# Transformer block: state-space mixer, windowed attention and feed-forward

A Trainium2 kernel in Tile, and a series of changes to it. Each change is traced through the code, then its result is given.

The kernel projects the normalised input into state-space inputs, then runs an attention phase, a mixing phase and a feed-forward phase, with most matmul operands split into a high and a low F32R part. In `att_phase`, 128 steps (four blocks of 32; four steps per head) each issue `scores` and `transp` work, and every fourth a `pv_head`, in the sequence given by `ORDER`, while `Unit.advance` spreads the generators `hT_unit`, `qk_unit`, `v_unit` and `ssm_unit` over windows of steps. The tensor engine accumulates in PSUM tiles of the tags `pf`, `pj`, `pt` and `sc`, and the scalar and vector engines evacuate them into SBUF tiles. The scheduler derives all semaphores from tile accesses, and a tile waits at its first write until a slot of its tag is free. With `PINA` set, the tensor-engine instructions of this phase also keep program order.

## The inputs

The reference program's inputs, by name, type and shape:

~~~text
x: float32 [1, 2048, 1024]
norm_mix_g: float32 [1, 1024]
w_in: float32 [1, 1024, 2048]
ssm_lam_re: float32 [1, 32, 64]
ssm_lam_im: float32 [1, 32, 64]
ssm_log_dt: float32 [1, 32]
ssm_b_re: float32 [1, 32, 64, 16]
ssm_b_im: float32 [1, 32, 64, 16]
ssm_c_re: float32 [1, 32, 16, 64]
ssm_c_im: float32 [1, 32, 16, 64]
ssm_d: float32 [1, 32, 16]
ssm_w_glu: float32 [1, 512, 512]
ssm_b_glu: float32 [1, 512]
attn_rel_bias: float32 [1, 8, 257]
norm_ssm_out_g: float32 [1, 512]
norm_att_out_g: float32 [1, 512]
w_out: float32 [1, 1024, 1024]
norm_ffn_g: float32 [1, 1024]
w_gate: float32 [1, 1024, 2816]
w_up: float32 [1, 1024, 2816]
w_down: float32 [1, 2816, 1024]
norm_final_g: float32 [1024]
~~~

## The kernel

This version passes the check below. Parts that the changes do not touch are left out, as marked.

~~~python
import math
from contextlib import ExitStack
import concourse.bass as bass
import concourse.tile as tile
from concourse import mybir
from concourse.masks import make_identity
F32 = mybir.dt.float32
F32R = mybir.dt.float32r
I32 = mybir.dt.int32
AF = mybir.ActivationFunctionType
ALU = mybir.AluOpType
AX = mybir.AxisListType
P = 128
SEQ, D = 2048, 1024
KT = D // P
DS = 512
NG, CH, NS = 32, 16, 64
NPR = NG // 2
L = 8
NC = SEQ // L
GB, GP = 4, 2
H, HD = 8, 64
SB = 512
NSB = SEQ // SB
FF = 2816
NF = FF // P
HALF = 1024
EPS = 1e-6
LAG = 1
HTS = 9, 5
SW = 15
CUT = -5, -1, 3, 7, 13, 18, 23
ORDER = "sfpt"
PINA = True
X1B = 6
MAGIC = 12582912.0
class Ordered:
    def __init__(self, tc):
        self.tc = tc
    def matmul(self, *a, **b):
        return self.tc.keep_in_program_order(self.tc.nc.tensor.matmul(*a, **b))
    def transpose(self, *a, **b):
        return self.tc.keep_in_program_order(self.tc.nc.tensor.transpose(*a, **b))
class K:
    def __init__(self, tc, io):
        self.tc, self.nc, self.io = tc, tc.nc, io
        self.n = 0
        self.te = Ordered(tc)
        self.ta = self.te if PINA else tc.nc.tensor
    def t(self, pool, tag, shape, dt=F32, **kw):
        self.n += 1
        return pool.tile(list(shape), dt, tag=tag, name=f"{tag}_{self.n}", **kw)
def f32(ap):
    return ap.bitcast(F32)
def newton(k, pool, ps, n, w):
    V = k.nc.vector
    v, f, y, o = (k.t(pool, t, [P, w]) for t in ("nv", "nf", "ny", "no"))
    V.tensor_scalar(v[:], ps, 1.0 / n, EPS, op0=ALU.mult, op1=ALU.add)
    V.tensor_copy(f[:], v[:].bitcast(I32))
    V.tensor_scalar(f[:], f[:], -0.5, 1597463007.0, op0=ALU.mult, op1=ALU.add)
    V.tensor_copy(y[:].bitcast(I32), f[:])
    V.tensor_scalar(v[:], v[:], -0.5, None, op0=ALU.mult)
    for a, b in ((y, o), (o, y), (y, o)):
        V.tensor_tensor(f[:], a[:], a[:], op=ALU.mult)
        V.tensor_tensor(f[:], f[:], v[:], op=ALU.mult)
        V.scalar_tensor_tensor(b[:], f[:], 1.5, a[:], op0=ALU.add, op1=ALU.mult)
    return o
def tok_sums(k, te, ps, c, sq):
    for i in range(4):
        te.matmul(ps[:, c + i : c + i + 1], sq[:, i * P : (i + 1) * P], k.ones[:], start=True, stop=True)
def spread(k, te, pb, o, c):
    for i in range(4):
        te.matmul(pb[:, i * P : (i + 1) * P], o[:, c + i : c + i + 1].to_broadcast([P, P]), k.ident[:], start=True, stop=True)
def rstd_steps(k, te, psum, pool, tag, sq, n, out):
    nt = out.shape[-1] // P
    ps = k.t(psum, *tag)
    for i in range(nt):
        te.matmul(ps[:, i : i + 1], sq[:, i * P : (i + 1) * P], k.ones[:], start=True, stop=True)
    o = newton(k, pool, ps[:, :nt], n, nt)
    yield
    pb = k.t(psum, *tag)
    for i in range(nt):
        te.matmul(pb[:, i * P : (i + 1) * P], o[:, i : i + 1].to_broadcast([P, P]), k.ident[:], start=True, stop=True)
    k.nc.scalar.copy(out, pb[:, : nt * P])
    yield
def mm3(te, out, whi, wlo, xhi, xlo, first, last):
    te.matmul(out, whi, xhi, start=first, stop=False)
    te.matmul(out, whi, xlo, start=False, stop=False)
    te.matmul(out, wlo, xhi, start=False, stop=last)
def split(k, hi, lo, raw, lo_eng=None):
    nc = k.nc
    nc.scalar.copy(hi, raw)
    (lo_eng or nc.gpsimd).tensor_tensor(lo, raw, f32(hi), op=ALU.subtract)
def ssm_prologue(k, ident, psum, S):
    tc, nc, io = k.tc, k.nc, k.io
    V = nc.vector
    with tc.tile_pool(name="pro", bufs=1) as p:
        p2 = p
        lr, li, ld = (k.t(p, n, [P, NPR]) for n in ("lr", "li", "ld"))
        nc.sync.dma_start(lr[:], io["lam_re"])
        nc.sync.dma_start(li[:], io["lam_im"])
        nc.sync.dma_start(ld[:], io["log_dt"])
        br, bi, cr, ci = (k.t(p, n, [P, NPR, CH]) for n in ("br", "bi", "cr", "ci"))
        nc.sync.dma_start(br[:], io["b_re"])
        nc.sync.dma_start(bi[:], io["b_im"])
        nc.sync.dma_start(cr[:], io["c_re"])
        nc.sync.dma_start(ci[:], io["c_im"])
        ddt = k.t(p, "ddt", [CH, NG])
        nc.sync.dma_start(ddt[:], io["ssm_d"])
        cnt = [0]
        def sm(dt=F32):
            cnt[0] += 1
            return k.t(p, f"s{cnt[0]}", [P, NPR], dt)
        def ts(in0, s1, s2=None, op0=ALU.mult, op1=ALU.add):
            o = sm()
            if s2 is None:
                V.tensor_scalar(o[:], in0[:], s1, None, op0=op0)
            else:
                V.tensor_scalar(o[:], in0[:], s1, s2, op0=op0, op1=op1)
            return o
        def tt(a, b, op):
            o = sm()
            V.tensor_tensor(o[:], a[:], b[:], op=op)
            return o
        def stt(a, s, b, op0, op1):
            o = sm()
            V.scalar_tensor_tensor(o[:], a[:], s, b[:], op0=op0, op1=op1)
            return o
        def rnd(a, s):
            m = ts(a, s, MAGIC, ALU.mult, ALU.add)
            return ts(m, MAGIC, None, ALU.subtract)
        def poly(r, cs):
            o = ts(r, cs[0], cs[1])
            for c in cs[2:]:
                o = tt(o, r, ALU.mult)
                o = ts(o, c, None, ALU.add)
            return o
        def pow2(kk):
            f = ts(kk, 127.0, 8388608.0, ALU.add, ALU.mult)
            i = sm(I32)
            V.tensor_copy(i[:], f[:])
            return i
        def exp_(x):
            x = ts(x, -104.0, 89.0, ALU.max, ALU.min)
            kk = rnd(x, 1.4426950408889634)
            r = stt(kk, -0.693359375, x, ALU.mult, ALU.add)
            r = stt(kk, 2.12194440e-4, r, ALU.mult, ALU.add)
            e = poly(r, [1 / 5040, 1 / 720, 1 / 120, 1 / 24, 1 / 6, 0.5, 1.0, 1.0])
            k1 = ts(kk, -100.0, 100.0, ALU.max, ALU.min)
            k2 = tt(kk, k1, ALU.subtract)
            a, b = pow2(k1), pow2(k2)
            o = sm()
            V.tensor_tensor(o[:], e[:], f32(a[:]), op=ALU.mult)
            o2 = sm()
            V.tensor_tensor(o2[:], o[:], f32(b[:]), op=ALU.mult)
            return o2
        dt = exp_(ld)
        zr, zi = tt(lr, dt, ALU.mult), tt(li, dt, ALU.mult)
        er = exp_(zr)
        kk = rnd(zi, 2.0 / math.pi)
        r = stt(kk, -1.5703125, zi, ALU.mult, ALU.add)
        r = stt(kk, -4.837512969970703125e-4, r, ALU.mult, ALU.add)
        r = stt(kk, -7.54978995489188216e-8, r, ALU.mult, ALU.add)
        r2 = tt(r, r, ALU.mult)
        sp = poly(r2, [2.7557319e-6, -1.9841270e-4, 8.3333333e-3, -1.6666667e-1])
        sp = tt(sp, r2, ALU.mult)
        sn = stt(sp, 1.0, r, ALU.mult, ALU.mult)
        sn = tt(sn, r, ALU.add)
        cp = poly(r2, [-2.7557319e-7, 2.4801587e-5, -1.3888889e-3, 4.1666667e-2])
        cp = tt(cp, r2, ALU.mult)
        cp = tt(cp, r2, ALU.mult)
        cs = stt(r2, -0.5, cp, ALU.mult, ALU.add)
        cs = ts(cs, 1.0, None, ALU.add)
        k4 = rnd(kk, 0.25)
        m = stt(k4, -4.0, kk, ALU.mult, ALU.add)
        m2 = tt(m, m, ALU.mult)
        cm = ts(m2, -1.0, 7.0, ALU.mult, ALU.add)
        cm = tt(cm, m2, ALU.mult)
        cm = ts(cm, -1.0 / 6.0, 1.0, ALU.mult, ALU.add)
# ... lines 180 to 190 left out
        fi = tt(tt(tt(ai, lr, ALU.mult), tt(a1, li, ALU.mult), ALU.subtract), rden, ALU.mult)
        def cmul(our, oui, xr, xi, yr, yi, shape, eng=V, neg_im=False):
            t1, t2 = k.t(p2, "cm1", [P, 1152], bufs=2), k.t(p2, "cm2", [P, 1152], bufs=2)
            n = 1
            for s in shape:
                n *= s
            def v(tl):
                a = tl[:, :n]
                if len(shape) == 3:
                    return a.rearrange("p (a b c) -> p a b c", a=shape[0], b=shape[1])
                return a.rearrange("p (a b) -> p a b", a=shape[0])
# ... lines 202 to 209 left out
        def bc(a, n):
            return a.unsqueeze(2).to_broadcast([P, NPR, n])
# ... lines 212 to 217 left out
        def extend(tr, ti, base, n):
            def b(a):
                return a[:, :, base : base + 1].to_broadcast([P, NPR, n])
            o = 1 if tr.shape[2] == 9 else 0
            cmul(tr[:, :, base + 1 : base + 1 + n], ti[:, :, base + 1 : base + 1 + n],
                 tr[:, :, o : o + n], ti[:, :, o : o + n], b(tr), b(ti), [NPR, n])
# ... lines 224 to 238 left out
        def pw(t_, a, b):
            return t_[:, :, a:b].unsqueeze(3).to_broadcast([P, NPR, b - a, CH])
        def ch(t_, n):
            return t_[:].unsqueeze(2).to_broadcast([P, NPR, n, CH])
# ... lines 243 to 270 left out
        for b_ in range(4):
# ... lines 272 to 276 left out
            for g0 in (0, 4):
                ps = k.t(psum, "pp", [P, 4, P])
                for g in range(4):
                    nc.tensor.matmul(ps[:CH, g, :], bb[:, 8 * b_ + g0 + g, :], vg[:, g0 + g, : 8 * CH], start=True, stop=True)
                nc.scalar.copy(kt[:, g0 : g0 + 4, 1, :], ps[:CH])
            V.tensor_tensor(kt[:, :, 1, :CH], kt[:, :, 1, :CH], dm[:, gs], op=ALU.add)
            nc.sync.dma_start(S["kt"][:, gs].rearrange("c g m -> c (g m)"), kt[:].rearrange("c g a m -> c (g a m)"))
def u_phase(k, ident, S):
    tc, nc, io = k.tc, k.nc, k.io
    with ExitStack() as cx:
        p1 = cx.enter_context(tc.tile_pool(name="u1", bufs=1))
        p2 = cx.enter_context(tc.tile_pool(name="u2", bufs=2))
        p3 = cx.enter_context(tc.tile_pool(name="u3", bufs=4))
        psum = cx.enter_context(tc.tile_pool(name="ups", bufs=6, space=bass.MemoryType.PSUM))
        psum2 = cx.enter_context(tc.tile_pool(name="ups2", bufs=2, space=bass.MemoryType.PSUM))
# ... lines 292 to 294 left out
        X, ST = {}, {}
# ... lines 296 to 314 left out
                    nc.gpsimd.tensor_tensor(acc[:], acc[:], sq[:], op=ALU.add)
                if each:
                    each(q)
            ST[b] = acc
        def mm(b, f, ps, q):
            fs = slice(f * P, (f + 1) * P)
            mm3(te, ps[:], wh[:, q, fs], wl[:, q, fs], X[b][q][0][:], X[b][q][1][:], q == 0, q == KT - 1)
        def sums(b):
            ps = k.t(psum, "ps", [P, 512])
            tok_sums(k, te, ps, 0, ST[b])
            ST[b] = newton(k, p2, ps[:, :4], D, 4)
        def spread_(b):
            ps = k.t(psum, "ps", [P, 512])
            spread(k, te, ps, ST[b], 0)
            nc.scalar.copy(rsn[:, 2 * b : 2 * b + 2, :], ps[:].rearrange("p (j c) -> p j c", j=2))
        def evac(b, f, ps):
            us = k.t(p2, "us", [P, 2, NC])
            nc.vector.tensor_tensor(us[:], ps[:].rearrange("p (j c) -> p j c", j=2), rsn[:, 2 * b : 2 * b + 2, :], op=ALU.mult)
            nc.sync.dma_start(S["u"][f * P : (f + 1) * P, 2 * b : 2 * b + 2, :], us[:])
        def group(b, f):
            ps = k.t(psum, "ps", [P, 512])
            for q in range(KT):
                mm(b, f, ps, q)
            return ps
        pss = [k.t(psum, "ps", [P, 512]) for _ in range(4)]
        def first(q):
            for f in range(4):
                mm(0, f, pss[f], q)
        prep(0, first)
        sums(0)
        for b in range(1, 4):
            prep(b)
            p0 = group(b, 0)
            if b == 1:
                spread_(0)
                for f in range(4):
                    evac(0, f, pss[f])
            sums(b)
            p1 = group(b, 1)
            spread_(b)
            evac(b, 0, p0)
            evac(b, 1, p1)
            for f in (2, 3):
                evac(b, f, group(b, f))
        ssm_prologue(k, ident, psum2, S)
def ssm_unit(k, p, psum, S, b, eng):
    nc = k.nc
    F = GB * CH
    U = k.t(p, "U", [P, GB, NC])
    for j in range(L):
        nc.sync.dma_start(U[j * CH : (j + 1) * CH], S["u"][b * F : (b + 1) * F, j, :].rearrange("(g c) t -> c g t", c=CH))
    gs = slice(GB * b, GB * b + GB)
    bst = k.t(p, "Bst", [P, GB, P])
    nc.sync.dma_start(bst[:].rearrange("p g m -> p (g m)"), S["bst"][b // 2][:, (b % 2) * GB * P : (b % 2 + 1) * GB * P])
    tm = k.t(p, "Tm", [P, GB, P])
    for i in range(L):
        nc.sync.dma_start(tm[i * CH : (i + 1) * CH], S["kt"][:, gs, P - CH * i : 2 * P - CH * i])
    vm = k.t(p, "Vm", [P, GB, P])
    nc.sync.dma_start(vm[:], S["v"].rearrange("q g c n m -> (c n) (q g) m")[:, gs, CH:])
    yield
    X = k.t(p, "X", [P, 2, GP, NC])
    for q in range(GP):
        ps = k.t(psum, "pj", [P, 2, NC], bufs=2)
        for g2 in range(2):
            k.ta.matmul(ps[:, g2, :], bst[:, 2 * q + g2, :], U[:, 2 * q + g2, :], start=True, stop=True)
        for g2 in range(2):
            for c in range(2):
                nc.scalar.copy(X[g2 * NS : (g2 + 1) * NS, c, q, :], ps[c * NS : (c + 1) * NS, g2, :])
        yield
    a8 = S["a8"]
    qs = slice(GP * b, GP * b + GP)
    X5 = X[:].rearrange("p r q (k s) -> p r q k s", s=16)
    def step(dst, src, ar, aw, n):
        t = k.t(p, "st1", [P, 2, GP, 16])
        t2 = k.t(p, "st2", [P, 2, GP, 16])
        eng.tensor_tensor(t[:, :, :, :n], src, ar, op=ALU.mult)
        eng.tensor_tensor(t2[:, :, :, :n], src[:, ::-1], aw, op=ALU.mult)
        eng.tensor_tensor(dst, dst, t[:, :, :, :n], op=ALU.add)
        eng.tensor_tensor(dst, dst, t2[:, :, :, :n], op=ALU.add)
    def cst(idx, sw, n):
        ar = a8[:, 0, qs, idx].unsqueeze(1).to_broadcast([P, 2, GP])
        ar = ar.unsqueeze(3).to_broadcast([P, 2, GP, n])
        aw = S[sw][:, :, qs].unsqueeze(3).to_broadcast([P, 2, GP, n])
        return ar, aw
    c1 = cst(0, "sw1", 16)
    for s in range(1, 16):
        step(X5[:, :, :, :, s], X5[:, :, :, :, s - 1], *c1, 16)
        yield
    c16 = cst(15, "sw16", 1)
    for kb in range(1, 16):
        step(X5[:, :, :, kb : kb + 1, 15], X5[:, :, :, kb - 1 : kb, 15], *c16, 1)
        yield
    for c in range(2):
        for e in range(2):
            t = k.t(p, "fx", [P, GP, 15, 15])
            E = X5[:, e, :, 0:15, 15].unsqueeze(3).to_broadcast([P, GP, 15, 15])
            pw = a8[:, c if e == 0 else 1 - c, qs, 0:15].unsqueeze(2).to_broadcast([P, GP, 15, 15])
            eng.tensor_tensor(t[:], E, pw, op=ALU.mult)
            eng.tensor_tensor(X5[:, c, :, 1:16, 0:15], X5[:, c, :, 1:16, 0:15], t[:],
                              op=ALU.subtract if e == 1 and c == 0 else ALU.add)
            yield
    XG = k.t(p, "XG", [P, GB, NC])
    XGv = XG[:].rearrange("p (q g) c -> p q g c", g=2)
    nc.gpsimd.memset(XG[:, :, 0:1], 0.0)
    for g2 in range(2):
        for c in range(2):
            nc.sync.dma_start(XGv[c * NS : (c + 1) * NS, :, g2, 1:], X[g2 * NS : (g2 + 1) * NS, c, :, : NC - 1])
    for _ in range(4):
        yield
    Y = k.t(p, "X", [P, GB, NC])
    for q in range(GP):
        ps = k.t(psum, "pj", [P, 2, NC], bufs=2)
        for g2 in range(2):
            g = 2 * q + g2
            k.ta.matmul(ps[:, g2, :], tm[:, g, :], U[:, g, :], start=True, stop=False)
            k.ta.matmul(ps[:, g2, :], vm[:, g, :], XG[:, g, :], start=False, stop=True)
        nc.scalar.copy(Y[:, 2 * q : 2 * q + 2, :], ps[:])
        if q == GP - 1:
            for j in range(L):
                nc.sync.dma_start(S["y"][b * F : (b + 1) * F, j, :].rearrange("(g c) t -> c g t", c=CH), Y[j * CH : (j + 1) * CH])
        yield
SSM_N = 1 + GP + 15 + 15 + 4 + 4 + GP
class Unit:
    def __init__(self, gen, n, s0, s1, pre=0):
        self.gen, self.n, self.s0, self.s1, self.pre, self.done = gen, n, s0, s1, pre, 0
    def advance(self, s):
        if s < self.s0 - self.pre:
            return
        want = 1
        if s >= self.s0:
            want += -(-(self.n - 1) * (s - self.s0 + 1) // (self.s1 - self.s0))
        if s >= self.s1 - 1:
            want = self.n + 1
        while self.done < want:
            self.done += 1
            if next(self.gen, self) is self:
                self.done = 1 << 30
def att_phase(k, ident, S):
    tc, nc, io = k.tc, k.nc, k.io
    with ExitStack() as cx:
        aw = cx.enter_context(tc.tile_pool(name="aw", bufs=1))
        aa = cx.enter_context(tc.tile_pool(name="aa", bufs=1))
        pv = cx.enter_context(tc.tile_pool(name="av", bufs=8))
        sp = cx.enter_context(tc.tile_pool(name="ssm", bufs=1))
        psum = cx.enter_context(tc.tile_pool(name="aps", bufs=1, space=bass.MemoryType.PSUM))
        psum2 = cx.enter_context(tc.tile_pool(name="aps2", bufs=1, space=bass.MemoryType.PSUM))
        hT, vts, qk = {}, {}, {}
        def load_w(src, f):
            raw = k.t(aw, "raw", [P, 1024], bufs=2)
            nc.sync.dma_start(raw[:].rearrange("p (q f) -> p q f", f=f), src.rearrange("(q p) f -> p q f", p=P))
            wh, wl = k.t(aw, "wh", [P, 1024], F32R, bufs=4), k.t(aw, "wl", [P, 1024], F32R, bufs=4)
            split(k, wh[:], wl[:], raw[:], k.wlo_eng)
            return wh, wl
        def hT_unit(sb):
            hT[sb] = hi, lo = [[k.t(aw, f"{n}{q}", [P, SB], F32R) for q in range(KT)] for n in ("hi", "lo")]
            ts = slice(sb * SB, (sb + 1) * SB)
            xts = []
            def load(q):
                xts.append(k.t(aw, "xt", [P, SB], bufs=3))
                nc.sync.dma_start(xts[q][:], io["xt"][q * P : (q + 1) * P, ts])
            for q in range(2):
                load(q)
            for q in range(KT):
                yield
                if q + 2 < KT:
                    load(q + 2)
                xt = xts[q]
                nc.vector.scalar_tensor_tensor(xt[:], xt[:], k.gm[:, q : q + 1], S["rsn"][:, ts], op0=ALU.mult, op1=ALU.mult)
                nc.scalar.copy(hi[q][:], xt[:])
                nc.gpsimd.tensor_tensor(lo[q][:], xt[:], f32(hi[q][:]), op=ALU.subtract)
            yield
        HT_N = 2 + KT
        def qk_unit(sb, pr):
            ws = [load_w(io["w_in"][:, c0 : c0 + P], P) for c0 in (DS + pr * P, 2 * DS + pr * P)]
            yield
            hi, lo = hT[sb]
            ts = [(k.t(aa, "q2h", [P, SB], F32R, bufs=3), k.t(aa, "q2l", [P, SB], F32R, bufs=3), k.t(aa, "k2", [P, 2 * SB], F32R, bufs=3)) for _ in range(2)]
            qk[sb, pr] = ts
            if sb > 0:
                for hh in range(2):
                    nc.sync.dma_start(f32(ts[hh][2][:, :SB]), S["k"][(sb - 1) % 2, 2 * pr + hh])
            for c in range(2):
                ps = k.t(psum, "pf", [P, 512], bufs=2)
                wh, wl = ws[c]
                for q in range(KT):
                    cs = slice(q * P, (q + 1) * P)
                    mm3(k.ta, ps[:], wh[:, cs], wl[:, cs], hi[q][:], lo[q][:], q == 0, q == KT - 1)
                    if q < KT - 1:
                        yield
                for hh in range(2):
                    q2h, q2l, k2 = ts[hh]
                    a = slice(hh * 64, hh * 64 + 64)
                    o = slice(64 - hh * 64, 128 - hh * 64)
                    if c == 0:
                        nc.scalar.activation(q2h[a, :], ps[a, :], AF.Copy, scale=-0.125)
                        nc.vector.scalar_tensor_tensor(q2l[a, :], ps[a, :], -0.125, f32(q2h[a, :]), op0=ALU.mult, op1=ALU.subtract)
                        nc.sync.dma_start(f32(q2h[o, :]), f32(q2h[a, :]))
                        nc.sync.dma_start(f32(q2l[o, :]), f32(q2l[a, :]))
                    else:
                        nc.scalar.copy(k2[a, SB:], ps[a, :])
                        nc.vector.tensor_tensor(k2[o, SB:], ps[a, :], f32(k2[a, SB:]), op=ALU.subtract)
                        if sb < NSB - 1:
                            nc.sync.dma_start(S["k"][sb % 2, 2 * pr + hh], f32(k2[:, SB:]))
                yield
        QK_N = 1 + 2 * KT
        def v_unit(sb, fh):
            for i in range(4):
                vts[4 * sb + i, fh] = k.t(pv, f"v{fh}", [P, H // 2, 2 * HD], F32R)
            c0 = 3 * DS + fh * 256
            ws = [load_w(io["w_in"][r * 512 : (r + 1) * 512, c0 : c0 + 256], 256) for r in range(2)]
            yield
            hi, lo = hT[sb]
            for i in range(4):
                ps = k.t(psum, "pf", [P, 256], bufs=2)
                ic = slice(i * P, (i + 1) * P)
                for q in range(KT):
                    cs = slice((q % 4) * 256, (q % 4 + 1) * 256)
                    wh, wl = (w[:, cs] for w in ws[q // 4])
                    k.ta.matmul(ps[:], hi[q][:, ic], wh, start=q == 0, stop=False)
                    k.ta.matmul(ps[:], hi[q][:, ic], wl, start=False, stop=False)
                    k.ta.matmul(ps[:], lo[q][:, ic], wh, start=False, stop=q == KT - 1)
                    if q % 2 and q < KT - 1:
                        yield
                vt = vts[4 * sb + i, fh]
                pv3 = ps[:].rearrange("p (h d) -> p h d", h=4)
                nc.scalar.copy(vt[:, :, :HD], pv3)
                nc.vector.tensor_tensor(vt[:, :, HD:], pv3, f32(vt[:, :, :HD]), op=ALU.subtract)
                yield
        V_N = 1 + 4 * 4
        class Head:
            pass
        def scores(st):
            sb, pr, hh, qp = st
            h = 2 * pr + hh
            if qp == 0:
                hd = st_head[sb, h] = Head()
                hd.nb = k.t(aa, "nb", [P, 640], bufs=2)
                nc.sync.dma_start(hd.nb[:], bass.AP(S["nb"].tensor, S["nb"].offset + h * 768 + 1, [[1, P], [1, 640]]))
                nc.gpsimd.memset(hd.nb[0:64, 0:64], 1e30)
                nc.gpsimd.memset(hd.nb[64:128, 576:640], 1e30)
                hd.s = {}
                hd.p = None
            hd = st_head[sb, h]
            q2h, q2l, k2 = qk[sb, pr][hh]
            k0 = max(qp, 4) if sb == 0 else qp
            nk = (qp + 5 - k0) * P
            half = nk // 2 if nk > 512 else nk
            nch = nk // half
            ps = k.t(psum2, "sc", [P, 2, 512])
            for c in range(nch):
                cols = slice(k0 * P + c * half, k0 * P + (c + 1) * half)
                for n, q2 in ((0, q2h), (1, q2l)):
                    k.ta.matmul(ps[:, c, :half], q2[:, qp * P : (qp + 1) * P], k2[:, cols], start=n == 0, stop=n == 1)
            s = k.t(aa, "s", [P, 640], bufs=4)
            mn, sm, rs = (k.t(aa, n, [P, 1], bufs=4) for n in ("mn", "sm", "rs"))
            nc.vector.tensor_tensor_reduce(
                s[:, :nk].rearrange("p (a b) -> p a b", a=nch), ps[:, :nch, :half],
                hd.nb[:, nk - 1 :: -1].rearrange("p (a b) -> p a b", a=nch), 1.0, 3e38, ALU.add, ALU.min, mn[:])
            nc.scalar.activation(s[:, :nk], s[:, :nk], AF.Exp, bias=mn[:], scale=-1.0, accum_out=sm[:])
            nc.vector.reciprocal(rs[:], sm[:])
            nc.gpsimd.tensor_scalar(s[:, :nk], s[:, :nk], rs[:], 1.0, op0=ALU.mult, op1=ALU.mult)
            hd.s[qp] = s, k0
        def transp(st):
            sb, pr, hh, qp = st
            hd = st_head[sb, 2 * pr + hh]
            if qp == 0:
                hd.p = k.t(aa, "pth", [P, 5, 4, P], F32R), k.t(aa, "ptl", [P, 5, 4, P], F32R)
            pth, ptl = hd.p
            s, k0 = hd.s.pop(qp)
            pt = k.t(psum, "pt", [P, 5, P], bufs=1)
            for kb in range(k0, qp + 5):
                k.ta.transpose(pt[:, kb % 5, :], s[:, (kb - k0) * P : (kb - k0 + 1) * P], ident[:])
            runs = [(0, 5)] if sb else ([(4, 5)] if qp == 0 else [(4, 5), (0, qp)])
            for a, b in runs:
                nc.scalar.copy(pth[:, a:b, qp, :], pt[:, a:b, :])
                nc.vector.tensor_tensor(ptl[:, a:b, qp, :], pt[:, a:b, :], f32(pth[:, a:b, qp, :]), op=ALU.subtract)
        def pv_head(st):
            sb, pr, hh, _ = st
            h = 2 * pr + hh
            pth, ptl = st_head[sb, h].p
            if hh == 0:
                yas[sb, pr] = k.t(aa, "ya", [P, SB])
            ya = yas[sb, pr]
            yp = k.t(psum, "pj", [P, 512], bufs=2)
            kbs = [4] + [kb for kb in (range(5, 8) if sb == 0 else (0, 1, 2, 3, 5, 6, 7))]
            for n, kb in enumerate(kbs):
                a, b = max(0, kb - 4), min(3, kb) + 1
                vt = vts[4 * (sb - 1) + kb, h // 4][:, h % 4, :]
                for m, px in ((0, pth), (1, ptl)):
                    k.ta.matmul(yp[:, a * P : b * P], vt, px[:, kb % 5, a:b, :].rearrange("p a b -> p (a b)"),
                                     start=n == 0 and m == 0, stop=n == len(kbs) - 1 and m == 1)
            yt = k.t(aa, "yt", [64, SB])
            nc.scalar.copy(yt[:], yp[64:128, :])
            nc.vector.tensor_tensor(ya[hh * 64 : hh * 64 + 64, :], yp[0:64, :], yt[:], op=ALU.add)
            if hh == 1:
                nc.sync.dma_start(S["ya"][sb, pr * P : (pr + 1) * P, :], ya[:])
        def after(s):
            if s >= LAG + 1 and steps[s - LAG - 1][3] == 3:
                pv_head(steps[s - LAG - 1])
            if LAG <= s < len(steps) + LAG:
                transp(steps[s - LAG])
        st_head, yas = {}, {}
        steps = [(sb, pr, hh, qp) for sb in range(NSB) for pr in range(4) for hh in range(2) for qp in range(4)]
        for g in hT_unit(0), qk_unit(0, 0):
            for _ in g:
                pass
        units = []
        for sb in range(NSB):
            g0 = sb * 32
            if sb > 0:
                units += [Unit(hT_unit(sb), HT_N, g0 - HTS[0], g0 - HTS[1], 2), Unit(qk_unit(sb, 0), QK_N, g0 + CUT[0], g0 + CUT[1], 3)]
            units += [Unit(v_unit(sb, 0), V_N, g0 + CUT[1], g0 + CUT[2], 2), Unit(qk_unit(sb, 1), QK_N, g0 + CUT[2], g0 + CUT[3], 2),
                      Unit(qk_unit(sb, 2), QK_N, g0 + CUT[3], g0 + CUT[4], 2), Unit(v_unit(sb, 1), V_N, g0 + CUT[4], g0 + CUT[5], 2),
                      Unit(qk_unit(sb, 3), QK_N, g0 + CUT[5], g0 + CUT[6], 2)]
        for b in range(NG // GB):
            units.append(Unit(ssm_unit(k, sp, psum, S, b, k.ssm_eng), SSM_N, 2 + SW * b, 2 + SW * (b + 1)))
        N = len(steps)
        for s in range(N + LAG + 1):
            for o in ORDER:
                if o == "s" and s < N:
                    scores(steps[s])
                elif o == "t" and LAG <= s < N + LAG:
                    transp(steps[s - LAG])
                elif o == "p" and s >= LAG + 1 and steps[s - LAG - 1][3] == 3:
                    pv_head(steps[s - LAG - 1])
                elif o == "f" and s < N:
                    for u in units:
                        u.advance(s)
def mix_phase(k, psum, S):
    tc, nc, io = k.tc, k.nc, k.io
    te = k.te
    with ExitStack() as cx:
        my = cx.enter_context(tc.tile_pool(name="my", bufs=1))
        mz = cx.enter_context(tc.tile_pool(name="mz", bufs=1))
        mx = cx.enter_context(tc.tile_pool(name="mx", bufs=1))
        gs, ga, bg = (k.t(mz, n, [P, 4]) for n in ("gs", "ga", "bg"))
        nc.sync.dma_start(gs[:], io["g_ssm"])
        nc.sync.dma_start(ga[:], io["g_att"])
        nc.sync.dma_start(bg[:], io["b_glu"])
        BIG = ("big", [P, 1024])
        W, Wg = {}, {}
        def load_wg():
            for q in range(4):
                wgh, wgl = Wg[q] = k.t(my, f"wgh{q}", [P, DS], F32R), k.t(my, f"wgl{q}", [P, DS], F32R)
                raw = k.t(mz, "sg", [P, DS], bufs=4)
                nc.sync.dma_start(raw[:], io["w_glu"][q * P : (q + 1) * P, :])
                split(k, wgh[:], wgl[:], raw[:], nc.vector)
        def load_wo():
            for n, q in enumerate((4, 5, 6, 7, 0, 1, 2, 3)):
                W[q] = k.t(mx, f"woh{q}", [P, D], F32R), k.t(mx, f"wol{q}", [P, D], F32R)
                raw = k.t(mx, "xt", [P, 1024], bufs=2)
                nc.sync.dma_start(raw[:], io["w_out"][q * P : (q + 1) * P, :])
                split(k, W[q][0][:], W[q][1][:], raw[:], nc.vector if n % 2 else nc.gpsimd)
        def squares(src):
            sq = k.t(mz, "sq", [P, SB], bufs=2)
            for f in range(4):
                if f == 0:
                    nc.scalar.activation(sq[:], src[f], AF.Square)
                else:
                    t = k.t(mz, "sg", [P, SB], bufs=4)
                    nc.scalar.activation(t[:], src[f], AF.Square)
                    nc.gpsimd.tensor_tensor(sq[:], sq[:], t[:], op=ALU.add)
            return sq
# ... lines 678 to 695 left out
        def glu(b):
            for f in range(4):
                ps = k.t(psum, *BIG)
                cs = slice(f * P, (f + 1) * P)
                for q in range(4):
                    mm3(te, ps[:, :512], Wg[q][0][:, cs], Wg[q][1][:, cs], b.g[q][0][:], b.g[q][1][:], q == 0, q == 3)
                sg = k.t(mz, "sg", [P, SB], bufs=4)
                nc.scalar.activation(sg[:], ps[:, :512], AF.Sigmoid, bias=bg[:, f : f + 1])
                nc.vector.tensor_tensor(b.ys[f][:], b.ys[f][:], sg[:], op=ALU.mult)
            b.sqs = squares([y[:] for y in b.ys])
        def rstd1(b):
            ps = k.t(psum, *BIG)
            tok_sums(k, te, ps, 0, b.sqa)
            tok_sums(k, te, ps, 4, b.sqs)
            b.o = newton(k, mz, ps[:, :8], DS, 8)
        def rstd2(b):
            pb = k.t(psum, *BIG)
            for c in range(2):
                spread(k, te, pb[:, c * 512 : (c + 1) * 512], b.o, 4 * c)
            for c, (ys, g) in enumerate(((b.ya, ga), (b.ys, gs))):
                for f in range(4):
                    nc.vector.scalar_tensor_tensor(ys[f][:], ys[f][:], g[:, f : f + 1], pb[:, c * 512 : (c + 1) * 512],
                                                   op0=ALU.mult, op1=ALU.mult)
        def mixed(b):
            b.m = {}
            for n, (q, y) in enumerate(zip((4, 5, 6, 7, 0, 1, 2, 3), b.ya + b.ys)):
                mh, ml = b.m[q] = k.t(mx, f"mh{q}", [P, SB], F32R), k.t(mx, f"ml{q}", [P, SB], F32R)
                split(k, mh[:], ml[:], y[:], nc.gpsimd if n % 2 else nc.vector)
# ... lines 724 to 768 left out
def ffn_phase(k, psum, S, xr):
    tc, nc, io = k.tc, k.nc, k.io
    with ExitStack() as cx:
        fa = cx.enter_context(tc.tile_pool(name="fa", bufs=1))
        fb = cx.enter_context(tc.tile_pool(name="fb", bufs=1))
        rsn = S["rsn"]
        BIG = ("big", [P, 1024])
        def build(hf):
            hT = {}
            for c in range(2):
                ts = slice(hf * HALF + c * 512, hf * HALF + (c + 1) * 512)
                for q in range(KT):
                    hi, lo = k.t(fa, f"hi{q}_{c}", [P, 512], F32R), k.t(fa, f"lo{q}_{c}", [P, 512], F32R)
                    xt = k.t(fa, "x1", [P, 512], bufs=X1B)
                    nc.sync.dma_start(xt[:], S["x1"][q * P : (q + 1) * P, ts])
                    nc.vector.scalar_tensor_tensor(xt[:], xt[:], k.gf[:, q : q + 1], rsn[:, ts], op0=ALU.mult, op1=ALU.mult)
                    split(k, hi[:], lo[:], xt[:], nc.gpsimd if q % 2 else nc.vector)
                    hT[q, c] = hi, lo
            return hT
# ... lines 788 to 808 left out
        def load_d(f):
            raw = k.t(fb, "rawd", [P, 1024], bufs=2)
            nc.sync.dma_start(raw[:], io["w_down"][f * P : (f + 1) * P, :])
            dh, dl = k.t(fb, "dh", [P, 1024], F32R, bufs=2), k.t(fb, "dl", [P, 1024], F32R, bufs=2)
            split(k, dh[:], dl[:], raw[:])
            return dh, dl
# ... lines 815 to 882 left out
def block_kernel(tc, io, phases="pusamf"):
# ... lines 884 to 886 left out
    with ExitStack() as cx:
        dram = cx.enter_context(tc.tile_pool(name="dram", bufs=1, space=bass.MemoryType.DRAM))
        cp = cx.enter_context(tc.tile_pool(name="const", bufs=1))
        def pp():
            return tc.tile_pool(name="psum", bufs=4, space=bass.MemoryType.PSUM)
        S = {
# ... lines 893 to 910 left out
        with tc.tile_pool(name="nbp", bufs=1) as p:
# ... lines 912 to 917 left out
        with pp() as psum, tc.tile_pool(name="mf", bufs=1) as mf:
# ... lines 919 to 925 left out
    def pairs(v):
        return np.ascontiguousarray(v.reshape(NPR, 2, NS, -1).transpose(1, 2, 0, 3).reshape(P, NPR, -1))
    def cols(v):
        return np.ascontiguousarray(v.reshape(-1, P).T)
# ... lines 930 to 942 left out
def kernel(**inputs):
    import numpy as np
    import concourse.bacc as bacc
    from concourse.bass_utils import run_bass_kernel_spmd
    nc = bacc.Bacc("TRN2", target_bir_lowering=False, num_devices=1)
    arrays, io = {}, {}
    for name, a in layout(inputs).items():
        arrays[f"in_{name}"] = a
        io[name] = nc.dram_tensor(f"in_{name}", a.shape, mybir.dt.from_np(a.dtype), kind="ExternalInput").ap()
    io["out"] = nc.dram_tensor("out", (D, SEQ), F32, kind="ExternalOutput").ap()
# ... lines 953 to 957 left out
~~~

## The check

Each version is built for the chip and then run in the instruction-level simulator with its race detector on. The run must end, and the outputs must be finite and agree with the reference within bounds. A version can fail by a data race (a PSUM bank conflict among them), a semaphore race, a deadlock, NaN or inf, wrong values, a read of memory that it has not written, or a refusal by the build. The simulator fills memory that was never written with NaN and refuses most reads of bytes that still belong to an earlier tile. Tile gives a tile its slot at its first write; tiles of one tag take their slots in the order in which the code first writes them, while other ready work may be reordered; a deadlock over slots is found when the kernel is built.

## Change 1, to the kernel above

~~~diff
--- before.py
+++ after.py
@@ -27,9 +27,9 @@
 HALF = 1024
 EPS = 1e-6
 LAG = 1
-HTS = 9, 5
+HTS = 9.5, 7
 SW = 15
-CUT = -5, -1, 3, 7, 13, 18, 23
+CUT = -8, -1.5, 3.2, 8, 13.3, 18.6, 24
 ORDER = "sfpt"
 PINA = True
 X1B = 6
~~~

The change moves the `HTS` and `CUT` window boundaries, some to fractional values, so `hT_unit`, `qk_unit` and `v_unit` are spread over different steps. Two things are to be checked: whether every read of the single-slot `hi`/`lo` tiles by one block's units precedes their rewriting by the next `hT_unit`, and whether the three slots of `q2h`, `q2l` and `k2` free without depending on work queued behind them.

`units` lists one block's units before the next block's. With g0 = 32·sb, `qk_unit(sb - 1, 3)` ends at s1 - 1, which is step g0 - 9. `hT_unit(sb)` has s0 = g0 - 9.5, so its first `nc.scalar.copy(hi[q][:], xt[:])` also falls in step g0 - 9, later in the list. All reads of the old tiles are issued first, and the rewrite ends in step g0 - 8 before `qk_unit(sb, 0)` issues its first matmul.

Each `qk_unit` writes two tiles per tag, so with three slots its second needs the first tile of the preceding pair. Units 1 and 3 evacuate `c == 0` in g0 + 5 and g0 + 20, after the freeing `scores` of g0 + 3 and g0 + 19. Unit 2 evacuates in g0 + 10 and needs `scores` of g0 + 11. Only its `c == 1` matmuls, in the second `pf` slot, and `pt` or `pj` work stand ahead of that; the next `pf` tile comes in g0 + 14. Unit 0 evacuates in g0 - 6 and needs g0 - 5, with no `pf` tile between. No circle forms.

Verdict: it passes the check.

Result: the version passed the check.

## Change 2, on top of change 1

~~~diff
--- before.py
+++ after.py
@@ -26,11 +26,11 @@
 NF = FF // P
 HALF = 1024
 EPS = 1e-6
-LAG = 1
+LAG = 2
 HTS = 9.5, 7
 SW = 15
 CUT = -8, -1.5, 3.2, 8, 13.3, 18.6, 24
-ORDER = "sfpt"
+ORDER = "tsfp"
 PINA = True
 X1B = 6
 MAGIC = 12582912.0
@@ -457,7 +457,7 @@
         pv = cx.enter_context(tc.tile_pool(name="av", bufs=8))
         sp = cx.enter_context(tc.tile_pool(name="ssm", bufs=1))
         psum = cx.enter_context(tc.tile_pool(name="aps", bufs=1, space=bass.MemoryType.PSUM))
-        psum2 = cx.enter_context(tc.tile_pool(name="aps2", bufs=1, space=bass.MemoryType.PSUM))
+        psum2 = cx.enter_context(tc.tile_pool(name="aps2", bufs=2, space=bass.MemoryType.PSUM))
         hT, vts, qk = {}, {}, {}
         def load_w(src, f):
             raw = k.t(aw, "raw", [P, 1024], bufs=2)
@@ -494,7 +494,7 @@
                 for hh in range(2):
                     nc.sync.dma_start(f32(ts[hh][2][:, :SB]), S["k"][(sb - 1) % 2, 2 * pr + hh])
             for c in range(2):
-                ps = k.t(psum, "pf", [P, 512], bufs=2)
+                ps = k.t(psum, "pj", [P, 512], bufs=2)
                 wh, wl = ws[c]
                 for q in range(KT):
                     cs = slice(q * P, (q + 1) * P)
@@ -525,7 +525,7 @@
             yield
             hi, lo = hT[sb]
             for i in range(4):
-                ps = k.t(psum, "pf", [P, 256], bufs=2)
+                ps = k.t(psum, "pj", [P, 256], bufs=2)
                 ic = slice(i * P, (i + 1) * P)
                 for q in range(KT):
                     cs = slice((q % 4) * 256, (q % 4 + 1) * 256)
~~~

The change sets `LAG` to 2 and `ORDER` to `"tsfp"`, gives `sc` two slots, and moves the `pf` accumulators to tag `pj`. Two things are to be checked: whether `yp` can get a `pj` slot while `qk_unit` tiles await `q2h` slots freed by pinned `scores` matmuls, and whether the next head's `pth`/`ptl` writes can wait for `pv_head` without blocking it.

`qk_unit(0, 2)` puts its `c == 0` accumulator in `pj` at step 8. In step 10 `want` is 11, so that chain ends and the `c == 1` accumulator takes the second `pj` slot. Evacuating `c == 0` writes `q2h` for both heads. The three `q2h` slots hold both tiles of `qk_unit(0, 1)` and the new first tile, so the second needs the first tile of `qk_unit(0, 1)`, which `scores` reads in steps 8 to 11.

Step 10 ends with `pv_head` for steps 4 to 7, so `yp` is a third `pj` tile. The `c == 0` slot waits for `q2h`, `q2h` waits for `scores` of step 11, and those matmuls are pinned behind those of `yp`. The `c == 1` slot needs matmuls of steps 11 and 12, pinned there too. Neither slot is ever freed.

The `pth` order alone closes no circle: step 10's transposes only fill `pt`, and just the copies wait for `pv_head`. Here that `pv_head` never starts, so the new `pth` waits too. The build deadlocks.

Verdict: it deadlocks.

Result: the version deadlocked.

~~~text
DeadlockException: Deadlock detected!
Tile hi0_797_3022 (needed by I-3156, InstTensorCopy from kernel.py::483) is waiting for a slot of tag 'hi0' of pool 'aw' (bufs=1); all of that tag's slots are held by hi0_431_1590.
Tile xt_849_3158 (needed by I-3159, InstDMACopy from kernel.py::474) is waiting for a slot of tag 'xt' of pool 'aw' (bufs=3); all of that tag's slots are held by xt_813_3038, xt_814_3040, xt_848_3153.
Tile hi1_798_3023 (needed by I-3161, InstTensorCopy from kernel.py::483) is waiting for a slot of tag 'hi1' of pool 'aw' (bufs=1); all of that tag's slots are held by hi1_432_1591.
Tile hi2_799_3024 (needed by I-3166, InstTensorCopy from kernel.py::483) is waiting for a slot of tag 'hi2' of pool 'aw' (bufs=1); all of that tag's slots are held by hi2_433_1592.
[cut]
~~~

## Change 3, on top of change 1

~~~diff
--- before.py
+++ after.py
@@ -31,7 +31,7 @@
 SW = 15
 CUT = -8, -1.5, 3.2, 8, 13.3, 18.6, 24
 ORDER = "sfpt"
-PINA = True
+PINA = False
 X1B = 6
 MAGIC = 12582912.0
 class Ordered:
@@ -494,7 +494,7 @@
                 for hh in range(2):
                     nc.sync.dma_start(f32(ts[hh][2][:, :SB]), S["k"][(sb - 1) % 2, 2 * pr + hh])
             for c in range(2):
-                ps = k.t(psum, "pf", [P, 512], bufs=2)
+                ps = k.t(psum, "pj", [P, 512], bufs=2)
                 wh, wl = ws[c]
                 for q in range(KT):
                     cs = slice(q * P, (q + 1) * P)
@@ -525,7 +525,7 @@
             yield
             hi, lo = hT[sb]
             for i in range(4):
-                ps = k.t(psum, "pf", [P, 256], bufs=2)
+                ps = k.t(psum, "pj", [P, 256], bufs=2)
                 ic = slice(i * P, (i + 1) * P)
                 for q in range(KT):
                     cs = slice((q % 4) * 256, (q % 4 + 1) * 256)
~~~

The change stops pinning the attention phase's tensor-engine instructions to program order and moves the `qk_unit` and `v_unit` accumulators from tag `pf` to `pj`. Two things are to be checked: whether each `start=True` matmul in `ssm_unit` stays clear of the other half's open accumulation group in the same `pj` bank, and whether the two `pj` slots always free without depending on a later `pj` tile.

For `Y`, each half `g2` is a `tm` matmul with `start=True, stop=False` and then a `vm` matmul, and both halves lie in one 2 KiB `pj` bank. The Trainium skill's page "PSUM — Partial Sum Buffer" states that a starting matmul clears the written-bits of the whole bank, so a start between the two would make `vm` overwrite. Unpinned, accesses to one bank of one tile are still serialized as written: half 0 closes before half 1 starts. The projections are one-matmul groups, and clearing bits leaves their data.

The `pj` tiles that wait longest are those of `qk_unit(sb, 2)`, first written in steps g0 + 8 and g0 + 10. They need `q2h` and `k2` slots freed by `scores` of g0 + 11. Its `sc` slot needs an `s` slot, freed by `transp` of g0 + 6, which needs `pth`, freed by the `yp` of step g0 + 5. `qk_unit(sb, 0)`, from g0 - 8, reaches back likewise to the `yp` of g0 - 11. Both are earlier `pj` tiles, and unpinned `scores` can pass later waiting ones.

Verdict: it passes the check.

Result: the version passed the check.

## Change 4, on top of change 3

~~~diff
--- before.py
+++ after.py
@@ -457,7 +457,7 @@
         pv = cx.enter_context(tc.tile_pool(name="av", bufs=8))
         sp = cx.enter_context(tc.tile_pool(name="ssm", bufs=1))
         psum = cx.enter_context(tc.tile_pool(name="aps", bufs=1, space=bass.MemoryType.PSUM))
-        psum2 = cx.enter_context(tc.tile_pool(name="aps2", bufs=1, space=bass.MemoryType.PSUM))
+        psum2 = cx.enter_context(tc.tile_pool(name="aps2", bufs=2, space=bass.MemoryType.PSUM))
         hT, vts, qk = {}, {}, {}
         def load_w(src, f):
             raw = k.t(aw, "raw", [P, 1024], bufs=2)
~~~

The change gives the `psum2` pool two buffers, so score tiles of tag `sc` alternate between two slots. Two things are to be checked: whether `sc`, `pt` and `pj` together fit the eight PSUM banks, and whether unpinned `scores` work running further ahead still gets its `s` and `sc` slots without a circular wait on `transp` or `pv_head`.

An `sc` tile is [P, 2, 512] fp32, 4 KiB or two banks, so two slots take four. `pt` is 640 fp32, 2560 bytes, padded to two banks with one slot. The two `pj` slots take one bank each, and no tile carries tag `pf`. The sum is 4 + 2 + 2 = 8, all the banks there are.

Matmuls of `scores` at step t now need the `sc` slot of t - 2, released by that step's `tensor_tensor_reduce` once it has an `s` slot. With `bufs=4` that is the slot of t - 6, freed by its transposes. These need `pt`, whose copies need `pth`, freed by the preceding head's `pv_head`.

A circle would need that `pv_head` to lack a `pj` slot held by a tile waiting on step t. `qk_unit(sb, 2)` waits on t = g0 + 11, whose chain reaches `transp` of g0 + 5 and the `yp` of step g0 + 5; its own `pj` tiles start at g0 + 8. `qk_unit(sb, 0)` waits on g0 - 5, reaching the `yp` of g0 - 11, and starts at g0 - 8. Each chain ends in earlier tiles.

Verdict: it passes the check.

Result: the version passed the check.

## Change 5, on top of change 1

~~~diff
--- before.py
+++ after.py
@@ -30,7 +30,7 @@
 HTS = 9.5, 7
 SW = 15
 CUT = -8, -1.5, 3.2, 8, 13.3, 18.6, 24
-ORDER = "sfpt"
+ORDER = "stpf"
 PINA = True
 X1B = 6
 MAGIC = 12582912.0
~~~

The change reorders each step so that `transp` and then `pv_head` run directly after `scores`, with the units advanced last. Two things are to be checked: whether a new head's first writes to the single-slot `pth` and `ptl` can wait for the preceding head's `pv_head` without blocking it, and whether each unit's `q2h`, `k2` and `vts` tiles are written before the step that reads them.

`LAG` is 1, so a head of steps 4h to 4h+3 has its `pv_head` in step 4h+5, directly behind `transp` of step 4h+4. Those transposes fill `pt`, freed by the copies of step 4h+3, which go to the old head's `pth` and `ptl`. The new head's `nc.scalar.copy(pth[:, a:b, qp, :], pt[:, a:b, :])` waits for its slot. The next pinned matmuls are those of `yp`, which read the old `pth`, `ptl` and `vts` and need a `pj` slot that only `ssm_unit` and `yp` use. The next `transp` comes in step 4h+6, so the waiting copies run first.

Units end once s >= s1 - 1. With g0 = 32·sb, `qk_unit` 0 to 3 end in steps g0 - 2, g0 + 7, g0 + 13 and g0 + 23; their first `scores` come in g0, g0 + 8, g0 + 16 and g0 + 24. `v_unit(sb, 0)` ends in g0 + 3 and `v_unit(sb, 1)` in g0 + 18, ahead of the first `pv_head` calls that read them, in g0 + 5 and g0 + 21. Every tile is written in an earlier step.

Verdict: it passes the check.

Result: the version passed the check.

## Change 6, on top of change 5

~~~diff
--- before.py
+++ after.py
@@ -30,7 +30,7 @@
 HTS = 9.5, 7
 SW = 15
 CUT = -8, -1.5, 3.2, 8, 13.3, 18.6, 24
-ORDER = "stpf"
+ORDER = "tsfp"
 PINA = True
 X1B = 6
 MAGIC = 12582912.0
~~~

The change moves `transp` to the front of each step, followed by `scores`, the units and then `pv_head`. Two things are to be checked: whether the pinned matmuls between a new head's `transp` and the preceding head's `pv_head` can all proceed while `pth` and `ptl` await their single slots, and whether each `hd.s` entry is produced before `transp` pops it.

In step 4h+5 the sequence is `transp` of step 4h+4, `scores` of 4h+5, the units, then `pv_head` of the head of steps 4h to 4h+3. The transposes use `pt`, freed by copies into the old `pth`. `scores` needs `sc`, released by step 4h+4's reduce, whose `s` slot was freed by transposes of step 4h. Unit matmuls accumulate in `pf` or `pj` and read no `pth`. Two `qk_unit`s need `q2h` slots from later `scores`: `qk_unit(sb, 2)` evacuates in g0 + 10 (g0 = 32·sb) and needs g0 + 11, and `qk_unit(sb, 0)` evacuates in g0 - 6 and needs g0 - 5; in steps g0 + 9 and g0 - 7 their matmuls already own a `pf` slot, and by g0 + 13 and g0 - 3 the tile is free. So `pv_head` is reached and frees `pth` and `ptl`, and the waiting copies empty `pt` before the next `transp`, issued in step 4h+6.

`scores` stores `hd.s[qp] = s, k0` in step s. `transp(steps[s - LAG])` pops that entry with `LAG` = 1 in step s + 1, under the guard `LAG <= s`. The store falls one step before the pop, although `transp` now stands first.

Verdict: it passes the check.

Result: the version passed the check.

## Change 7, to the kernel above

~~~diff
--- before.py
+++ after.py
@@ -26,7 +26,7 @@
 NF = FF // P
 HALF = 1024
 EPS = 1e-6
-LAG = 1
+LAG = 2
 HTS = 9, 5
 SW = 15
 CUT = -5, -1, 3, 7, 13, 18, 23
~~~

The change raises `LAG` from 1 to 2, so `transp` and `pv_head` each run one step later relative to `scores`. Two things are to be checked: whether the four `s` slots cover every score tile live between `scores` and `transp`, and whether the `vts` tiles read by the later `pv_head` keep their slots until that read.

`scores` at step s starts the step, and `transp` of step s - 2 ends it. When the reduce of step s first writes its `s` tile, the tiles of s - 1 and s - 2 still await transposes, while those of s - 3 were issued at the end of step s - 1. Three tiles are live against `bufs=4`, and the slot taken belongs to step s - 4, transposed in step s - 2, ahead of these pinned matmuls.

`pv_head` for a head of steps 4h to 4h+3 now runs in step 4h+6. `v0` and `v1` have eight slots each and a block fills four, so block sb + 1 reuses those of sb - 1, last read by block sb. With g0 = 32·sb, heads 0 to 3 are read until g0 + 18 and `v_unit(sb + 1, 0)` starts its matmuls in g0 + 31; heads 4 to 7 are read until g0 + 34 and `v_unit(sb + 1, 1)` starts its matmuls in g0 + 45.

In step 4h+6 `pv_head` also precedes `transp` of step 4h+4, so the single `pth` and `ptl` are read before the next head rewrites them.

Verdict: it passes the check.

Result: the version passed the check.

## Change 8, on top of change 1

~~~diff
--- before.py
+++ after.py
@@ -30,7 +30,7 @@
 HTS = 9.5, 7
 SW = 15
 CUT = -8, -1.5, 3.2, 8, 13.3, 18.6, 24
-ORDER = "sfpt"
+ORDER = "sftp"
 PINA = True
 X1B = 6
 MAGIC = 12582912.0
~~~

The change swaps the last two parts of each step, so `transp` is issued before `pv_head` rather than after it. Two things are to be checked: whether a new head's writes to the single-slot `pth` and `ptl` can wait for the preceding head's `pv_head` without a circular wait, and whether the single `pt` slot is released before the next pinned `transp` needs it.

With `LAG` = 1 a head of steps 4h to 4h+3 has its last `transp` in step 4h+4, and its `pv_head` ends step 4h+5. Just ahead of it stands `transp` of step 4h+4, the next head's first. Its copies into `pth` and `ptl` wait for the one slot of each tag, but they are scalar and vector work. The pinned successor, the `yp` chain, reads the old `pth` and `ptl`, complete since step 4h+4, and `vts`: `v_unit(sb, 0)` ends in step 32·sb + 3 and its first reader is in 32·sb + 5. Its `pj` slot comes from `ssm_unit` or an earlier `yp`, whose evacuations wait on no `pth`. So `pv_head` completes and both slots free.

`pt` is one slot of two banks. The transposes of step 4h+4 get it once step 4h+3's copies, into the old head's own tiles, are done. It is held until the new copies run, which need only the `pv_head` queued right behind. The next pinned `transp` is in step 4h+6, behind that `pv_head`, so the wait points backward in program order.

Verdict: it passes the check.

Result: the version passed the check.

## Change 9, to the kernel above

~~~diff
--- before.py
+++ after.py
@@ -494,7 +494,7 @@
                 for hh in range(2):
                     nc.sync.dma_start(f32(ts[hh][2][:, :SB]), S["k"][(sb - 1) % 2, 2 * pr + hh])
             for c in range(2):
-                ps = k.t(psum, "pf", [P, 512], bufs=2)
+                ps = k.t(psum, "pj", [P, 512], bufs=2)
                 wh, wl = ws[c]
                 for q in range(KT):
                     cs = slice(q * P, (q + 1) * P)
~~~

The change allocates the `qk_unit` accumulators under PSUM tag `pj`, shared with `ssm_unit` and `pv_head`, and leaves `v_unit` on `pf`. Two things are to be checked: whether `ssm_unit` and `yp` can get a `pj` slot while `qk_unit` tiles await `q2h` slots freed by later pinned `scores` matmuls, and whether each accumulation spanning yields keeps its `pj` bank to itself.

In the last block `qk_unit(3, 2)` has the window 103 to 109. Its `c == 0` accumulator takes a `pj` slot in step 103 and its chain ends in step 105; `c == 1` takes the other in step 106, after `yp` of step 105 has returned it. Evacuating `c == 0` writes two `q2h` tiles, and the three slots hold both tiles of `qk_unit(3, 1)` and the new first one. The new second needs the first tile of `qk_unit(3, 1)`, which `scores` reads in steps 104 to 107.

`ssm_unit` 6 has the window 92 to 107, so its `Y` matmuls come in step 106, after the `qk_unit` in `units`, and need a third `pj` tile. The `c == 0` slot waits for `q2h`, which waits for `scores` of step 107, pinned behind the `Y` matmuls. The `c == 1` slot needs matmuls of steps 107 and 108, pinned there too. The circle is closed with both slots held.

Bank sharing is sound: [P, 512] and [P, 2, 256] fp32 tiles each fill one 2 KiB bank, and each slot is its own bank. The build deadlocks.

Verdict: it deadlocks.

Result: the version deadlocked.

~~~text
DeadlockException: Deadlock detected!
Tile XG_2340_9288 (needed by I-9289, InstMemset from kernel.py::418) is waiting for a slot of tag 'XG' of pool 'ssm' (bufs=1); all of that tag's slots are held by XG_2125_8364.
Tile U_2162_8526 (needed by I-8527, InstDMACopy from kernel.py::365) is waiting for a slot of tag 'U' of pool 'ssm' (bufs=1); all of that tag's slots are held by U_1923_7528.
Tile Tm_2164_8537 (needed by I-8538, InstDMACopy from kernel.py::371) is waiting for a slot of tag 'Tm' of pool 'ssm' (bufs=1); all of that tag's slots are held by Tm_1925_7539.
Tile Vm_2165_8546 (needed by I-8547, InstDMACopy from kernel.py::373) is waiting for a slot of tag 'Vm' of pool 'ssm' (bufs=1); all of that tag's slots are held by Vm_1926_7548.
[cut]
~~~
